# A change to a kernel

A Trainium2 kernel in raw Bass. Each change is traced through the code before it is run; then its result is given, and at the end why.

## The inputs

From the reference program:

~~~python
D_MODEL = 2048
BATCH = 1
SEQ = 256
DEPTH = 1
HEAD_DIM = 64
N_HEADS_SWA = 16
N_KV_SWA = 2
N_HEADS_FOX = 16
WINDOW = 128
BLOCK = 128
D_FF = 5632
CONV_WIDTH = 3
EPS = 1e-6
D_SWA = N_HEADS_SWA * HEAD_DIM
D_KV_SWA = N_KV_SWA * HEAD_DIM
D_FOX = N_HEADS_FOX * HEAD_DIM
D_MIX = D_SWA + D_FOX
D_IN = D_SWA + 2 * D_KV_SWA + 3 * D_FOX + N_HEADS_FOX
CTX_LEN = 256
GRID_W = 64
N_Q_HEADS = D_MODEL // (2 * HEAD_DIM)
N_KV_HEADS = N_Q_HEADS // 4
ATTN_WIDTH = N_Q_HEADS * HEAD_DIM
KV_WIDTH = N_KV_HEADS * HEAD_DIM
POOL_WINDOWS = (2, 4, 8, 16)
POOL_GROUPS = len(POOL_WINDOWS)
POOL_WIDTH = D_MODEL - ATTN_WIDTH
POOL_GROUP_DIM = POOL_WIDTH // POOL_GROUPS
MIX_WIDTH = ATTN_WIDTH + POOL_WIDTH
IN_WIDTH = ATTN_WIDTH + 2 * KV_WIDTH + POOL_WIDTH
D_FF_2 = 4 * D_MODEL
ROPE_BASE = 10000.0
N_MOD = 6
NEG_INF = -1e30
_drawn_inputs = setup_inputs
def setup_inputs(seed=0):
    out = dict(first_inputs(seed))
    for name, value in second_inputs(seed + 1).items():
        if name != "x":
            out[name + "_2"] = value
    return out
def setup_inputs(seed=0):
    import zlib
    import numpy as np
    out = dict(_drawn_inputs(seed))
    spreads = {}
    factors = {'conv_b': 3.515,
     'ctx_2': 6.005,
     'norm_attn_w_2': 8.0,
     'norm_mlp_w_2': 8.0,
     'b_ada_2': 2.928,
     'attn_sink_2': 8.0,
     'pool_scale_2': 4.858,
     'final_norm_w_2': 2.91}
    for name, (base, spread) in spreads.items():
        noise = np.random.default_rng([zlib.crc32(name.encode()), seed]).standard_normal(out[name].shape)
        drawn = base * np.exp(spread * noise) if base else spread * noise
        out[name] = __import__('jax').numpy.asarray(drawn.astype(out[name].dtype))
    for name, factor in factors.items():
        out[name] = (out[name] * factor).astype(out[name].dtype)
    return out
~~~

## The kernel

This version passes the check below. Parts that the changes do not touch are left out, as marked.

~~~python
from contextlib import ExitStack
import numpy as np
import concourse.bass as bass
from concourse import mybir
F32 = mybir.dt.float32
F32R = mybir.dt.float32r
ALU = mybir.AluOpType
ACT = mybir.ActivationFunctionType
AX_X = mybir.AxisListType.X
P = 128
TOK = 256
NB = TOK // P
D = 2048
KT = D // P
DH = 64
SCALE = DH ** -0.5
EPS = 1e-6
N = 512
# ... lines 19 to 21 left out
HEADS = 16
W_IN1 = 4368
QA, KA, VA, QB, KB, VB, FB = 0, 1024, 1152, 1280, 2304, 3328, 4352
FF1 = 5632
GV = N // 2
# ... lines 27 to 30 left out
Q2, K2, V2, U2 = 0, 1024, 1280, 1536
KV2 = 4
FF2 = 8192
GROUPS2 = 4
# ... lines 35 to 42 stand in the diff
C_ID, C_TRI, C_ONE, C_ALI, C_CAU, C_MASK, C_COS, C_SIN, C_END = 0, 128, 256, 384, 768, 1152, 2176, 2304, 2432
PHASES = [("in1", 9, 4), ("out1", 4, 4), ("up1a", 8, 4), ("down1a", 4, 4), ("up1b", 8, 4), ("down1b", 4, 4),
          ("up1c", 6, 4), ("down1c", 4, 3), ("in2", 5, 4), ("out2", 4, 4), ("mlp2", 32, 4)]
FIRST_LOAD, FIRST_EVAC = {}, {}
# ... lines 47 to 82 left out
def build(nc, a):
# ... lines 84 to 90 left out
    KB_ = 1024
# ... lines 92 to 98 left out
    region("ada", 24 * KB_)
    region("tmp", 18 * KB_)
    region("small", nc.sbuf_usable_end - top[0])
    small_at = [at["small"]]
    def place(name, shape, where, off=0, dt=F32):
        return nc.alloc_sbuf_tensor_at(name, shape, dt, offset=at[where] + off)
    def small(name, shape):
        t = nc.alloc_sbuf_tensor_at(name, shape, F32, offset=small_at[0])
        size = 4
        for n in shape[1:]:
            size *= n
        small_at[0] += (size + 31) // 32 * 32
        assert small_at[0] <= nc.sbuf_usable_end
        return t
# ... lines 113 to 115 left out
    h_hi = place("h_hi", [P, KT, TOK], "h", dt=F32R)
    h_lo = place("h_lo", [P, KT, TOK], "h", 16 * KB_, F32R)
    a_hi = place("a_hi", [P, KT, TOK], "act", dt=F32R)
    a_lo = place("a_lo", [P, KT, TOK], "act", 16 * KB_, F32R)
    y = place("y", [P, NB, D], "y")
    x = place("x", [P, NB, D], "x")
# ... lines 122 to 127 stand in the diff
    prod = place("prod", [P, 2, TOK], "tmp", 8 * KB_)
    row = place("row", [P, D], "tmp", 10 * KB_)
    p1 = place("p1", [P, NB, W_IN1], "act")
    sm1 = place("sm1", [P, 4, 3 * P], "y", 4 * KB_)
    pt1 = place("pt1", [P, 4, 3 * P], "y", 10 * KB_)
    slope_id = place("slope_id", [P, HEADS, P], "tmp")
    junk1 = place("junk1", [P, N], "tmp", 15 * KB_)
    assert 2 * W_IN1 * 4 <= (32 + 4) * KB_
    qk1 = place("qk1", [P, 26, TOK], "h")
    tab1 = place("tab1", [P, C_MASK - C_TRI], "h", 26 * KB_)
    cT = place("cT", [P, 3 * P], "h", 30 * KB_)
    TRI, ALI, CAU = 0, C_ALI - C_TRI, C_CAU - C_TRI
    slopes = 2.0 ** (-8.0 * np.arange(1, HEADS + 1) / HEADS)
    p2 = place("p2", [P, NB, W_IN2], "ada")
    c2 = place("c2", [P, NB, N], "ada", 20 * KB_)
    q2t = place("q2t", [P, 8, TOK], "y", 8 * KB_)
    k2t = place("k2t", [P, KV2, 2 * TOK], "act", 8 * KB_)
    sm2 = place("sm2", [P, 4, N], "act", 16 * KB_)
# ... lines 146 to 148 left out
    pool_w = place("pool_w", [P, 4, 2, PG], "h", 16 * KB_)
# ... lines 150 to 156 left out
    junk = place("junk", [P, N], "tmp", 8 * KB_)
    stage = place("stage", [P, 6, P], "y", 4 * KB_)
    ident = small("ident", [P, P])
    gains = small("gains", [P, 120])
    convw = small("convw", [P, 4, CTS])
    bada = small("bada", [P, 96])
    adac = small("adac", [P, 8, KT])
    silu = small("silu", [P, 2, KT])
    comb = small("comb", [P, KT])
    ones_col = small("ones_col", [P, 1])
    ones_again = small("ones_again", [P, 1])
    ssq = small("ssq", [P, 8])
    rstd = small("rstd", [P, 4])
    rstdx = small("rstdx", [P, NB])
    sq = small("sq", [P, NB, 4])
    mx = small("mx", [P, 4, 8])
    nm = small("nm", [P, 4, 8])
    rs = small("rs", [P, 4, 8])
    es = small("es", [P, 4, 8])
    sink1 = small("sink1", [P, HEADS])
    sink2 = small("sink2", [P, HEADS])
    nsink = small("nsink", [P, 2, HEADS])
    bforget = small("bforget", [P, HEADS])
# ... lines 180 to 186 stand in the diff
        return ctx.enter_context(nc.semaphore(name))
    x_in = [sem(f"x_in{g}") for g in range(4)]
    table_in, vec_in, vec2_in, misc_in = sem("table_in"), sem("vec_in"), sem("vec2_in"), sem("misc_in")
    raw_full = [sem(f"raw_full{i}") for i in range(4)]
    hi_ready, lo_ready, step_done = sem("hi_ready"), sem("lo_ready"), sem("step_done")
    bank_evac = sem("bank_evac")
    turned, up_read = sem("turned"), sem("up_read")
    base_ready, tap1, gelu_done, conv_used, a_first, a_ready = (
        sem("base_ready"), sem("tap1"), sem("gelu_done"), sem("conv_used"), sem("a_first"), sem("a_ready"))
    vec_turned, vec2_turned, cols_ready, cols2_ready, silu_e = (
        sem("vec_turned"), sem("vec2_turned"), sem("cols_ready"), sem("cols2_ready"), sem("silu_e"))
    ada_full = [sem("ada_full0"), sem("ada_full1")]
    ada_used, ada_summed, ada_col, ada_zero = sem("ada_used"), sem("ada_summed"), sem("ada_col"), sem("ada_zero")
    squared, mean_ready, root_ready, rstd_ready = sem("squared"), sem("mean_ready"), sem("root_ready"), sem("rstd_ready")
    xn_act, xn_dve, prep_turned, tmp_act, tmp_dve, prep_hi, h_ready = (
        sem("xn_act"), sem("xn_dve"), sem("prep_turned"), sem("tmp_act"), sem("tmp_dve"), sem("prep_hi"), sem("h_ready"))
    x_new = sem("x_new")
    vchain = sem("vchain")
    row_full, x_again, ctx_in, tab1_in, tab2_in, pool_in, final_in = (
        sem("row_full"), sem("x_again"), sem("ctx_in"), sem("tab1_in"), sem("tab2_in"), sem("pool_in"), sem("final_in"))
    y_zero, s_max = sem("y_zero"), sem("s_max")
    z_ready, e_ready, e1_ready, l_ready, lf_ready, c_done, c_ready = (
        sem("z_ready"), sem("e_ready"), sem("e1_ready"), sem("l_ready"), sem("lf_ready"), sem("c_done"), sem("c_ready"))
    slope_ready = sem("slope_ready")
    qk_turned, qk_act, qk_dve = sem("qk_turned"), sem("qk_act"), sem("qk_dve")
    s_ready, es_in, nm_ready, es_ready, p_ready, pt_turned, pt_ready, pt_used, o_evac = (
        sem("s_ready"), sem("es_in"), sem("nm_ready"), sem("es_ready"), sem("p_ready"), sem("pt_turned"),
        sem("pt_ready"), sem("pt_used"), sem("o_evac"))
    dup_ready, rope_done, pooled_mm, pooled_ev, mixed_mm, mixed_hi, mixed_lo = (
# ... lines 216 to 222 stand in the diff
    w_up1 = a["w_up"][0].rearrange("(t p) (two f) -> p t two f", p=P, two=2)
    w_in2, w_out2 = tiles(a["w_in_2"][0]), tiles(a["w_out_2"][0])
    w_up2, w_down2 = tiles(a["w_mlp_up_2"][0]), tiles(a["w_mlp_down_2"][0])
    w_ada = tiles(a["w_ada_2"][0])
# ... lines 227 to 229 left out
    PREP = {"in1": (0, 4), "out1": (4, 4), "up1": (8, 4), "in2": (12, 4), "ctx": (16, 4), "out2": (20, 2), "up2": (22, 4)}
# ... lines 231 to 238 left out
            if 1 <= t <= n:
                gain(t - 1)
            if t >= 2:
                fin(t - 2)
# ... lines 243 to 249 stand in the diff
    @block.sync
    def _(sp):
        for g in range(4):
            if g == 1:
                sp.wait_ge(vec_in, 16 * 9)
            sp.dma_start(x[:, :, g * N:g * N + N], tokens(a["x"])[:, :, g * N:g * N + N]).then_inc(x_in[g], 16)
        def load(l, src, d=0):
            if l >= 4:
                sp.wait_ge(lo_ready, 2 * l - 6 + 2 * d)
            for k in range(2):
                if len(src.shape) == 4:
                    dst, part = raw[:, l % 4, :, GV * k:GV * k + GV], src[:, :, k, :]
                else:
                    rows = slice(STEPK * k, STEPK * k + STEPK)
                    dst, part = raw[:, l % 4, rows, 0:src.shape[2]], src[:, rows, :]
                sp.dma_start(dst, part).then_inc(raw_full[l % 4], 16)
# ... lines 266 to 299 left out
        with sp.Fori(0, GROUPS2) as g:
            for c in range(4):
                chunk(l0 + 4 * c, w_up2, g * (4 * N) + c * N, g * 32)
            for c in range(4):
                for k in range(4):
                    load(l0 + 16 + 4 * c + k,
                         w_down2[:, bass.ds(g * KT + LOADK * k, LOADK), c * N:c * N + N], g * 32)
# ... lines 307 to 311 left out
    def _(pool):
# ... lines 313 to 315 left out
        pool.dma_start(stage[0:96, 5, :], a["b_ada_2"][0].rearrange("(t p) -> t p", p=P)).then_inc(vec2_in, 16)
        pool.wait_ge(x_in[3], 16)
        def ada(run):
            q, first, count = ADA_RUNS[run]
            part, n = ADA_ORDER[q][0], ADA_BASE[run]
# ... lines 321 to 327 stand in the diff
                tile(0, 0, None)
                tile(0, 1, None)
                with pool.Fori(1, count // 2) as t:
                    tile(t, 0, t * 2 - 1)
                    tile(t, 1, t * 2)
            else:
                with pool.Fori(0, count // 2) as t:
                    tile(t, 0, t * 2 + (n - 1))
                    tile(t, 1, t * 2 + n)
        def load_row(src):
            pool.dma_start(row[:], src.broadcast_to([P, D])).then_inc(row_full, 16)
        ada(0)
        pool.wait_ge(bank_evac, FIRST_EVAC["out1"])
        pool.dma_start(tab1[:], a["table"][:, C_TRI:C_MASK]).then_inc(tab1_in, 16)
        ada(1)
        pool.wait_ge(o_evac, 8)
        pool.wait_ge(squared, SQUARED["out1"])
        load_row(a["post_mix_g"])
        ada(2)
        pool.wait_ge(prep_turned, PREP["out1"][0] + 4)
        pool.dma_start(x[:], tokens(a["x"])).then_inc(x_again, 16)
# ... lines 349 to 361 stand in the diff
        pool.dma_start(tab2[:], a["table"][:, C_MASK:C_END]).then_inc(tab2_in, 16)
        pool.wait_ge(bank_evac, FIRST_EVAC["out2"])
        pool.dma_start(pool_a[:], a["pool_table"].rearrange("p b (g t) -> p b g t", g=4)).then_inc(pool_in, 16)
        pool.dma_start(pool_w[:], a["pool_w_2"][0].rearrange("g (c p) d -> p g c d", p=P)).then_inc(pool_in, 16)
        pool.wait_ge(g_stored, 16)
        pool.wait_ge(o_evac, 12)
        pool.wait_ge(mixed_lo, 8)
# ... lines 369 to 377 stand in the diff
        rows = [a["c_2"][0], a["c_ctx_2"], a["pre_mix_g"][0], a["grp_swa_g"][0], a["grp_fox_g"][0], a["pre_ffn_g"][0],
                a["norm_attn_w_2"][0], a["norm_mlp_w_2"][0], a["pool_scale_2"][0]]
        r0 = 0
        for v in rows:
# ... lines 382 to 385 left out
        act.dma_start(sink1[:], a["sinks"].broadcast_to([P, HEADS])).then_inc(misc_in, 16)
        act.dma_start(sink2[:], a["attn_sink_2"].broadcast_to([P, HEADS])).then_inc(misc_in, 16)
        act.dma_start(bforget[:], a["b_forget"].broadcast_to([P, HEADS])).then_inc(misc_in, 16)
# ... lines 389 to 404 left out
        def prep(name, gain, hi, shift=None, pre=None):
            n0, n = PREP[name]
            def scale(g):
# ... lines 408 to 410 left out
                for j in range(2):
                    k = 4 * g + j
                    out = (u_buf, conv)[g % 2][:].rearrange("p a b -> p (a b)")[:, TOK * j:TOK * j + TOK]
                    if gain is None:
                        ins = act.activation(out, tt(g % 2)[:, j, :], ACT.Copy)
                    elif shift is None:
                        ins = act.activation(out, tt(g % 2)[:, j, :], ACT.Copy, scale=gain[:, k:k + 1])
                    else:
                        ins = act.activation(out, tt(g % 2)[:, j, :], ACT.Identity, scale=gain[:, k:k + 1],
                                             bias=shift[:, k:k + 1])
                ins.then_inc(tmp_act, 1)
            def part(g):
# ... lines 423 to 438 left out
        def body(s, d=0, post=None, n=8):
            his(s + 3, 3, d)
            if post:
                post[0]()
            his(s + 6, 1, d)
            if post:
                post[1]()
            his(s + 7, n - 4, d)
# ... lines 447 to 462 left out
        s0 = 2 * FIRST_LOAD["in1"]
# ... lines 464 to 468 left out
        for h in range(HEADS):
            act.activation(slope_id[:, h, :], ident[:], ACT.Copy, scale=float(slopes[h] / SCALE)).then_inc(slope_ready, 1)
# ... lines 471 to 473 left out
        for b in range(NB):
            ins = act.activation(dup1[:, b], twice(p1[:, b, KA:KA + 2 * DH], 2), ACT.Copy)
        ins.then_inc(dup_ready, 1)
# ... lines 477 to 500 left out
        for n in range(2 * HEADS):
# ... lines 502 to 506 left out
            act.activation(pt1[:, n % 4, :], T[:, n % 2, 0:3 * P], ACT.Copy).then_inc(pt_ready, 1)
# ... lines 508 to 515 left out
        s0 = 2 * FIRST_LOAD["out1"]
# ... lines 517 to 531 left out
        def post1(u, tile, du=0, dt=0):
            def taps():
                act.wait_ge(turned, u + 1 + du)
                if u >= 1:
                    act.wait_ge(conv_used, u + du)
                for j in range(CK):
                    t = (tile + j) if j < 2 else (CT1 + tile + j - 2)
                    ins = act.activation(conv[:, j, :], tt(0)[:, j, :], ACT.Identity,
                                         scale=convw[:, 2, bass.ds(t + dt, 1)], bias=convw[:, 3, bass.ds(t + dt, 1)])
                ins.then_inc(base_ready, 1)
            def gelu():
                act.wait_ge(up_read, u + 1 + du)
                act.activation(conv[:, 0:2, :], conv[:, 0:2, :], ACT.Gelu_apprx_tanh).then_inc(gelu_done, 1)
            return taps, gelu
        tile = 0
        for g, n in zip("abc", UPS1):
            s0, u0 = 2 * FIRST_LOAD["up1" + g], UP0["up1" + g]
# ... lines 549 to 571 left out
        s0 = 2 * FIRST_LOAD["in2"]
# ... lines 573 to 579 left out
        for k, col in enumerate((0, N, K2, U2, U2 + N)):
            body(s0 + 8 * k, post=(turned_k, lambda: None) if k == 4 else None)
            evac(lambda b: p2[:, b, col:col + N], (0, 1, 0, 0, 1)[k], s=s0 + 8 * k + 8)
            if k == 2:
                evac(lambda b: c2[:, b, :], 1, s=s0 + 8 * k + 8)
                act.wait_ge(bank_evac, FIRST_EVAC["in2"] + 8)
                for b in range(NB):
                    ins = act.activation(dup2[:, NB + b], twice(c2[:, b, 0:KV2 * DH], KV2), ACT.Copy)
                ins.then_inc(dup_ready, 1)
# ... lines 589 to 609 left out
        for m in range(2 * HEADS):
# ... lines 611 to 614 left out
            act.activation(pt2[:, m % 4, :], T[:, m % 2, :], ACT.Copy).then_inc(pt_ready, 1)
# ... lines 616 to 620 left out
        s0 = 2 * FIRST_LOAD["out2"]
# ... lines 622 to 628 left out
        s0, u0 = 2 * FIRST_LOAD["mlp2"], UP0["mlp2"]
        def post2(u, du):
            def square():
                act.wait_ge(turned, u + 1 + du)
                act.wait_ge(a_ready, u + du)
                act.activation(conv[:], tt(0), ACT.Square).then_inc(up_read, 1)
            return square, lambda: None
        def group2(s, u, d, du, last=False):
            for c in range(4):
                body(s + 8 * c, d, post2(u + c - 1, du) if c else None)
                up_evac(c, s + 8 * c + 8, d, ACT.Relu)
            for c in range(4):
                body(s + 32 + 8 * c, d, None if c else post2(u + 3, du))
                if last and c:
                    new_squares("final")(c - 1)
            if last:
                new_squares("final")(3)
                root("final")
        with act.Fori(0, GROUPS2 - 1) as g:
            group2(s0, u0, g * 64, g * 4)
        group2(s0 + 64 * (GROUPS2 - 1), u0 + 4 * (GROUPS2 - 1), 0, 0, True)
    @block.vector
    def _(dve):
        chain = [0]
        def link(ins):
            chain[0] += 1
            ins.then_inc(vchain, 1)
            dve.wait_ge(vchain, chain[0])
# ... lines 657 to 665 left out
        def ada_op(run, k, d=0, dt=0):
            q, first, _ = ADA_RUNS[run]
            half, n = k % 2, ADA_BASE[run] + k
            dve.wait_ge(ada_full[half], 16 * (n // 2 + 1) + dt * 16)
# ... lines 670 to 676 stand in the diff
        def ada_zeros():
            dve.memset(ada_acc[:], 0.0).then_inc(ada_zero, 1)
        def ada_finish(q):
            dve.wait_ge(ada_summed, q + 1)
            part, bufs = ADA_ORDER[q]
            dve.tensor_tensor(adac[:, part, :], T[:, 3, 0:KT], bada[:, KT * part:KT * part + KT], ALU.add)
            if len(bufs) == 2:
                dve.tensor_tensor(adac[:, 6 + part, :], T[:, 3, KT:2 * KT], bada[:, KT * part:KT * part + KT], ALU.add)
            dve.memset(ones_again[:], 1.0).then_inc(ada_col, 1)
            if q in (1, 2, 3):
                ada_clear(q)
            dve.wait_ge(ada_col, q + 1)
        def ada_clear(q):
            dve.memset(ada_acc[:, 0:min(len(ADA_ORDER[q][1]), 2)], 0.0).then_inc(ada_zero, 1)
            dve.wait_ge(ada_zero, q + 2)
        def root(name, dst, width=D, w=NB):
            k = STAT[name]
            dve.wait_ge(squared, SQUARED[name])
            link(dve.tensor_reduce(ssq[:, 0:w], sq[:].rearrange("p b (h c) -> p (b h) c", c=NB * 4 // w), AX_X, ALU.add))
            dve.tensor_scalar(ssq[:, 0:w], ssq[:, 0:w], 1.0 / width, EPS, ALU.mult, ALU.add).then_inc(mean_ready, 1)
# ... lines 697 to 704 left out
        def prep(name, gain, hi, lo_out, shift=None, pre=None):
            n0, n = PREP[name]
            def scale(g):
# ... lines 708 to 710 left out
                for j in range(2, 4):
                    k = 4 * g + j
                    out = (u_buf, conv)[g % 2][:].rearrange("p a b -> p (a b)")[:, TOK * j:TOK * j + TOK]
                    if gain is None:
                        ins = dve.tensor_copy(out, tt(g % 2)[:, j, :])
                    elif shift is None:
                        ins = dve.tensor_scalar(out, tt(g % 2)[:, j, :], gain[:, k:k + 1], None, ALU.mult)
                    else:
                        ins = dve.tensor_scalar(out, tt(g % 2)[:, j, :], gain[:, k:k + 1], shift[:, k:k + 1],
                                                ALU.mult, ALU.add)
                ins.then_inc(tmp_dve, 1)
# ... lines 722 to 731 left out
        dve.tensor_copy(gains[:], T[:, 3, 0:120]).then_inc(cols_ready, 1)
# ... lines 733 to 742 left out
        s0 = 2 * FIRST_LOAD["in1"]
        with dve.Fori(0, 8) as i:
            for k in range(8):
                lo(s0 + 3 + k, i * 8)
                if k % 2 == 1:
                    half = (k // 2) % 2
                    dve.wait_ge(ada_full[half], 16 + i * 32 + 16 * (k // 4))
                    for c in range(2):
                        ins = dve.scalar_tensor_tensor(out=ada_acc[:, c, half, :], in0=ada_w[:, half, :],
                                                       scalar=silu[:, c, bass.ds(i * 2 + k // 4, 1)],
                                                       in1=ada_acc[:, c, half, :], op0=ALU.mult, op1=ALU.add)
                    ins.then_inc(ada_used, 1)
                    dve.wait_ge(ada_used, i * 4 + k // 2 + 1)
# ... lines 756 to 758 left out
        dve.tensor_copy(bada[:], T[:, 2, 0:96]).then_inc(cols2_ready, 1)
# ... lines 760 to 765 left out
        for b in range(NB):
            ins = dve.tensor_tensor(ct8[:, b, :], p1[:, b, FB:FB + HEADS], bforget[:], ALU.add)
# ... lines 768 to 772 left out
        dve.tensor_scalar(lf[:], lf[:], 1.0, None, ALU.add).then_inc(e1_ready, 1)
# ... lines 774 to 794 left out
        def sinks(n, slot, sink):
            dve.wait_ge(nm_ready, n + 1)
            dve.tensor_tensor(es[:, slot, :].rearrange("p (h b) -> p h b", b=NB), nm[:, slot, :].rearrange("p (h b) -> p h b", b=NB),
                              sink.unsqueeze(2).broadcast_to([P, 4, NB]), ALU.add).then_inc(es_in, 1)
# ... lines 799 to 829 left out
        s0 = 2 * FIRST_LOAD["out1"]
        dve.wait_ge(row_full, 16)
# ... lines 832 to 842 left out
        def residual(name):
            def add(g):
                for b in range(NB):
                    ins = dve.scalar_tensor_tensor(out=x[:, b, g * N:g * N + N], in0=y[:, b, g * N:g * N + N],
                                                   scalar=rstd[:, b:b + 1], in1=x[:, b, g * N:g * N + N],
                                                   op0=ALU.mult, op1=ALU.add)
                ins.then_inc(x_new, 1)
# ... lines 850 to 852 left out
        def body(s, d=0, post=None, n=8, adas=()):
            adas = list(adas)
            for k in range(n):
                lo(s + 3 + k, d)
                if post and k == 2:
                    post[0]()
                elif post and k == 3:
                    post[1]()
                elif not post or k >= 4:
                    left = n - k if not post else n - max(k, 4)
                    for _ in range(-(-len(adas) // left)):
                        ada_op(*adas.pop(0))
        def post1(u, tile, a_tile, du=0, dt=0):
            def taps():
                dve.wait_ge(base_ready, u + 1 + du)
                for tap in (1, 0):
                    k = 2 - tap
                    for j in range(CK):
                        t = (tile + j) if j < 2 else (CT1 + tile + j - 2)
                        ins = dve.scalar_tensor_tensor(out=conv[:, j, k:TOK], in0=tt(0)[:, j, 0:TOK - k],
                                                       scalar=convw[:, tap, bass.ds(t + dt, 1)], in1=conv[:, j, k:TOK],
                                                       op0=ALU.mult, op1=ALU.add)
                    if tap:
                        ins.then_inc(tap1, 1)
                        dve.wait_ge(tap1, u + 1 + du)
                ins.then_inc(up_read, 1)
            def product():
                hi, lo_ = (t[:, bass.ds(a_tile + dt, 2), :] for t in (a_hi, a_lo))
                dve.wait_ge(gelu_done, u + 1 + du)
                dve.tensor_tensor(prod[:], conv[:, 0:2, :], conv[:, 2:4, :], ALU.mult).then_inc(conv_used, 1)
                dve.wait_ge(conv_used, u + 1 + du)
                dve.tensor_copy(hi, prod[:]).then_inc(a_first, 1)
                dve.wait_ge(a_first, u + 1 + du)
                dve.tensor_tensor(lo_, prod[:], hi.bitcast(F32), ALU.subtract).then_inc(a_ready, 1)
            return taps, product
        def down_evac(c, e, d=0):
            dve.wait_ge(step_done, e + d)
            for b in range(NB):
                dve.tensor_tensor(y[:, b, c * N:c * N + N], y[:, b, c * N:c * N + N], G[:, 2 * (c % 2) + b, :],
                                  ALU.add).then_inc(bank_evac, 1)
        def times_row(c):
            dve.wait_ge(squared, SQUARED["up1"] + 2 * c + 2)
            cols = slice(c * N, c * N + N)
            link(dve.tensor_tensor(y[:, :, cols], y[:, :, cols], row[:, cols].unsqueeze(1).broadcast_to([P, NB, N]),
# ... lines 897 to 905 stand in the diff
                body(s0 + 2, n=6, adas=[(run_up, k) for k in range(first)])
            else:
                body(s0, adas=[(run_up, k) for k in range(first)])
            if fin_up is not None:
                ada_finish(fin_up)
            if g == "a":
                dve.wait_ge(y_zero, 2)
            if n == 8:
                with dve.Fori(0, n - 1) as i:
                    body(s0 + 8, i * 8, post1(u0, tile, 0, i, i * 2),
# ... lines 916 to 930 stand in the diff
                        dve.wait_ge(row_full, 32)
                    times_row(c - 1)
        times_row(3)
        root("y2", rstd)
        for g in range(4):
            residual("in2")(g)
        root("in2", rstdx)
        def combine(norm, part):
# ... lines 939 to 945 stand in the diff
        sin = tab2[:, SIN2:SIN2 + 2 * DH].rearrange("p (b r s d) -> p b r s d", b=NB, r=2, s=2)
        def rotate(b, first, heads, done):
            cols = slice(DH * first, DH * (first + heads))
            qk = p2[:, b, cols].rearrange("p (h d) -> p h d", d=DH)
            qk5 = p2[:, b, cols].rearrange("p (h r s d) -> p h r s d", r=2, s=2, d=16)
            rot5 = rot[:, 0:heads, :].rearrange("p h (r s d) -> p h r s d", r=2, s=2)
            for s in range(2):
                ins = dve.tensor_tensor(rot5[:, :, :, s, :], qk5[:, :, :, 1 - s, :],
                                        sin[:, b, :, s, :].unsqueeze(1).broadcast_to([P, heads, 2, 16]), ALU.mult)
            link(ins)
            link(dve.tensor_tensor(qk, qk, cos[:, b, :].unsqueeze(1).broadcast_to([P, heads, DH]), ALU.mult))
            dve.tensor_tensor(qk, qk, rot[:, 0:heads, :], ALU.add).then_inc(rope_done, 1)
# ... lines 958 to 962 left out
        s0 = 2 * FIRST_LOAD["in2"]
# ... lines 964 to 966 left out
        prep("ctx", comb, a_hi, a_lo, adac[:, 6, :], scale_rows(y, y, lambda g: rstd[:, 1:2]))
# ... lines 968 to 974 left out
        for b in range(NB):
            ins = dve.tensor_copy(dup2[:, b], twice(p2[:, b, K2:K2 + KV2 * DH], KV2))
        ins.then_inc(dup_ready, 1)
# ... lines 978 to 1003 left out
        s0 = 2 * FIRST_LOAD["out2"]
        dve.wait_ge(row_full, 48)
        for c in range(4):
# ... lines 1007 to 1009 left out
            for b in range(NB):
                dve.tensor_tensor(y[:, b, cols], G[:, 2 * (c % 2) + b, :], row[:, cols], ALU.mult).then_inc(bank_evac, 1)
            dve.wait_ge(bank_evac, FIRST_EVAC["out2"] + 2 * c + 2)
            dve.tensor_tensor(x[:, :, cols], x[:, :, cols], y[:, :, cols], ALU.add).then_inc(x_new, 1)
# ... lines 1014 to 1016 left out
        prep("up2", comb, h_hi, h_lo, adac[:, 3, :], scale_rows(x, y))
        def post2(u, c, du):
            def split():
                dve.wait_ge(up_read, u + 1 + du)
                dve.tensor_copy(a_hi[:, 4 * c:4 * c + 4, :], conv[:]).then_inc(a_first, 1)
                dve.wait_ge(a_first, u + 1 + du)
# ... lines 1023 to 1031 stand in the diff
                if last:
                    cols = slice(c * N, c * N + N)
                    dve.wait_ge(bank_evac, FIRST_EVAC["mlp2"] + 16 * GROUPS2 - 8 + 2 * c + 2)
# ... lines 1035 to 1046 stand in the diff
            cols = slice(g * N, g * N + N)
            for b in range(NB):
                ins = dve.scalar_tensor_tensor(out=y[:, b, cols], in0=x[:, b, cols], scalar=rstdx[:, b:b + 1],
                                               in1=final_row[:, cols], op0=ALU.mult, op1=ALU.mult)
            ins.then_inc(out_ready, 1)
    @block.tensor
    def _(pe):
        def step(s, parity, acts, kt, first, last, ready=None, d=0, width=N):
            pe.wait_ge(hi_ready, s + 1 + d)
            pe.wait_ge(lo_ready, s + 1 + d)
            if ready is not None:
                pe.wait_ge(*ready)
            for j in range(STEPK):
                wh, wl = w_hi[:, s % 4, j, 0:width], w_lo[:, s % 4, j, 0:width]
                for n, (hi, lo) in enumerate(acts):
                    for b in range(NB):
                        out = G[:, 2 * (parity if n == 0 else 1) + b, 0:width]
                        ah, al = hi[:, kt + j, b * P:b * P + P], lo[:, kt + j, b * P:b * P + P]
                        f, l = first and j == 0, last and j == STEPK - 1
                        pe.matmul(out, ah, wh, start=f, stop=False)
                        pe.matmul(out, ah, wl, start=False, stop=False)
                        mm = pe.matmul(out, al, wh, start=False, stop=l)
            mm.then_inc(step_done, 1)
        def steps(s, k0, k1, parity, acts, ready, e=None, d=0, de=0, per=8, width=N):
            if k0 == 0 and e is not None and not (isinstance(e, int) and e <= 0):
                pe.wait_ge(bank_evac, e + de)
            for k in range(k0, k1):
                step(s + k, parity, acts, STEPK * k, k == 0, k == per - 1, ready(k), d, width)
# ... lines 1075 to 1077 left out
        H, A = [(h_hi, h_lo)], [(a_hi, a_lo)]
        def turn_prep(name, src, waits=()):
            n0, n = PREP[name]
            for g in range(n):
# ... lines 1082 to 1091 left out
                for j in range(4):
                    for b in range(NB):
                        mm = pe.transpose(tt(g % 2)[:, j, b * P:b * P + P], src[:, b, (4 * g + j) * P:(4 * g + j + 1) * P],
                                          ident[:])
                mm.then_inc(prep_turned, 1)
        def ada_sum(q):
            pe.wait_ge(ada_used, ADA_END[q])
            if q >= 1:
                pe.wait_ge(ada_col, q)
            for c, acc in enumerate(accs(q)):
                for t in range(KT):
                    mm = pe.matmul(T[:, 3, KT * c + t:KT * c + t + 1], acc[:, t // 8, (t % 8) * P:(t % 8 + 1) * P], ones_col[:],
                                   start=True, stop=True)
            mm.then_inc(ada_summed, 1)
        pe.wait_ge(table_in, 16)
        pe.wait_ge(vec_in, 16 * 9)
        pe.transpose(T[:, 3, 0:120], stage[0:120, 0, :], ident[0:120, 0:120]).then_inc(vec_turned, 1)
        pe.wait_ge(cols_ready, 1)
        turn_prep("in1", x)
        s0, r = 2 * FIRST_LOAD["in1"], prepped("in1")
# ... lines 1112 to 1120 left out
        pe.transpose(T[:, 2, 0:96], stage[0:96, 5, :], ident[0:96, 0:96]).then_inc(vec2_turned, 1)
        ada_sum(0)
        pe.wait_ge(ada_col, 1)
        QK = ([QA + P * t for t in range(8)] + [-1, -2] + [QB + P * t for t in range(8)]
              + [KB + P * t for t in range(8)])
        for g in range(7):
# ... lines 1127 to 1135 left out
            for j, col in enumerate(QK[4 * g:4 * g + 4]):
                for b in range(NB):
                    src = p1[:, b, col:col + P] if col >= 0 else dup1[:, b, -1 - col].rearrange("p a d -> p (a d)")
                    mm = pe.transpose(tt(g % 2)[:, j, b * P:b * P + P], src, ident[:])
            mm.then_inc(qk_turned, 1)
# ... lines 1141 to 1144 left out
        def scores1(n):
# ... lines 1146 to 1156 left out
            for blk, (c0, w) in enumerate(((0, P), (P, 2 * P))):
                mm = pe.matmul(bank[:, c0:c0 + w], qk1[rows, q, P * blk:P * blk + P], qk1[rows, k, 0:w],
                               start=False, stop=blk == NB - 1)
            mm.then_inc(s_ready, 1)
        def turn_p(n, src, width):
# ... lines 1162 to 1164 left out
            for j in range(width // P):
                mm = pe.transpose(T[:, n % 2, P * j:P * j + P], src[:, P * j:P * j + P], ident[:])
            mm.then_inc(pt_turned, 1)
# ... lines 1168 to 1192 left out
        s0, e0, r = 2 * FIRST_LOAD["out1"], FIRST_EVAC["out1"], prepped("out1")
        with pe.Fori(0, 2) as i:
            for c in range(2):
                steps(s0 + 8 * c, 0, 8, c, H, r, e0 + 2 * (c - 1), i * 16, i * 4)
        turn_prep("up1", x)
        def turn_up(u, e, d=0, du=0, de=0):
            pe.wait_ge(bank_evac, e + de)
            if u >= 1:
                pe.wait_ge(up_read, u + du)
            for j in range(CK):
# ... lines 1203 to 1209 stand in the diff
            def ready(k, u0=u0):
                return a_ready, u0 + k + 1
            def up_pair(s, e, u, d, de, du, tail=False, finish=None):
                for c in range(2):
                    steps(s + 8 * c, 2, 8, c, H, r, d=d)
                    if tail and c == 1:
                        steps(sd, 0, 2, 0, A, ready, ed - 2, per=per)
                    else:
                        steps(s + 8 * c + 8, 0, 2, 1 - c, H, r, e + 2 * c, d, de)
                    turn_up(u + c, e + 2 * c + 2, d, du, de)
                    if c == 0 and finish is not None:
                        ada_sum(finish)
            steps(s0, 0, 2, 0, H, r, e0 - 2 if g != "a" else e0)
# ... lines 1223 to 1226 left out
            up_pair(s0, e0, u0, 0, 0, 0, finish=fin_up)
            with pe.Fori(0, n // 2 - 2) as i:
                up_pair(s0 + 16, e0 + 4, u0 + 2, i * 16, i * 4, i * 2)
            up_pair(s0 + 8 * n - 16, e0 + 2 * n - 4, u0 + n - 2, 0, 0, 0, tail=True)
            for c in range(4):
# ... lines 1232 to 1241 stand in the diff
        for k in range(2):
            steps(s0 + 8 * k, 0, 8, k, H, r, e0 + 2 * (k - 1))
        turn_prep("ctx", y)
        pe.wait_ge(bank_evac, e0 + 4)
        for k in range(8):
            step(s0 + 16 + k, 0, H + A, STEPK * k, k == 0, k == 7, (h_ready, PREP["ctx"][0] + k // 2 + 1))
        def turn_qk(g):
            pe.wait_ge(qk_act, 7 + g - 1)
            pe.wait_ge(qk_dve, 6 + g - 1)
            for j in range(4):
                for b in range(NB):
# ... lines 1253 to 1258 left out
                    mm = pe.transpose(out, src, ident[:])
            mm.then_inc(qk_turned, 1)
        steps(s0 + 24, 0, 8, 0, H, r, e0 + 6)
# ... lines 1262 to 1269 left out
        pe.wait_ge(bank_evac, e0 + 10)
# ... lines 1271 to 1282 left out
        def pv2(m):
# ... lines 1284 to 1289 left out
            for j in range(4):
                v = p2[:, j, V2 + kv:V2 + kv + DH] if j < 2 else c2[:, j - 2, 256 + kv:256 + kv + DH]
                mm = pe.matmul(T[:, 2 + b % 2, at_:at_ + DH], pt2[:, m % 4, P * j:P * j + P], v, start=j == 0, stop=j == 3)
            mm.then_inc(pt_used, 1)
# ... lines 1294 to 1296 left out
        for g in range(4):
            for c in range(2):
                for b in range(NB):
                    mm = pe.matmul(G[:, g, TOK * c:TOK * c + TOK], p2[:, b, U2 + PG * g + P * c:U2 + PG * g + P * c + P],
                                   pool_a[:, b, g, :], start=b == 0, stop=b == NB - 1)
            mm.then_inc(pooled_mm, 1)
        pe.wait_ge(pooled_ev, 4)
        for j in range(8):
# ... lines 1305 to 1307 left out
            for c in range(2):
                mm = pe.matmul(G[:, j % 4, 0:TOK], pool_w[:, g, c, P * dt:P * dt + P], pooled[:, 2 * g + c, :],
                               start=c == 0, stop=c == 1)
            mm.then_inc(mixed_mm, 1)
# ... lines 1312 to 1314 left out
        s0, e0, n0 = 2 * FIRST_LOAD["out2"], FIRST_EVAC["out2"], PREP["out2"][0]
        def r(k):
            return h_ready, n0 + min(k // 2, 1) + 1
        with pe.Fori(0, 2) as i:
# ... lines 1319 to 1339 stand in the diff
         "w_ada_2", "b_ada_2", "w_in_2", "attn_sink_2", "pool_w_2", "pool_scale_2", "w_out_2", "w_mlp_up_2",
         "w_mlp_down_2", "final_norm_w_2"]
def kernel(**inputs):
    import concourse.bacc as bacc
# ... lines 1344 to 1347 left out
    for name, value in [(n, inputs[n]) for n in NAMES] + [("table", table), ("pool_table", pool_table)]:
        value = np.ascontiguousarray(value)
        arrays["in_" + name] = value
        aps[name] = nc.dram_tensor("in_" + name, value.shape, mybir.dt.from_np(value.dtype), kind="ExternalInput").ap()
    aps["out"] = nc.dram_tensor("out", (1, TOK, D), F32, kind="ExternalOutput").ap()
# ... lines 1353 to 1355 left out
~~~

## The check

Each version is built for the chip and then run in the instruction-level simulator with its race detector on. The run must end, and the outputs must be finite and agree with the reference within bounds. A version can fail by a data race, a semaphore race, a deadlock, NaN or inf, wrong values, a read of memory that it has not written, or a refusal by the build. The simulator fills memory that was never written with NaN and refuses most reads of bytes that still belong to an earlier tile.

## Change 1, to the kernel above

~~~diff
--- before.py
+++ after.py
@@ -35,8 +35,9 @@
 WINDOWS = (2, 4, 8, 16)
 PG = 256
 ADA_HALF = 1024
-ADA_ORDER = ((0, (0, 1)), (5, (0,)), (2, (0,)), (3, (0,)), (1, (1, 2)), (4, (0,)))
+ADA_ORDER = ((0, (0, 1)), (2, (0,)), (3, (0,)), (4, (0,)), (1, (1, 2)), (5, (0,)))
 ADA_RUNS = ((0, 0, 32), (1, 0, 16), (1, 16, 16), (2, 0, 32), (4, 0, 16), (3, 0, 32), (4, 16, 16), (5, 0, 32))
+ADA_LAST = len(ADA_RUNS) - 1
 ADA_BASE = [sum(r[2] for r in ADA_RUNS[:n]) for n in range(len(ADA_RUNS))]
 ADA_END = [max(b + r[2] for b, r in zip(ADA_BASE, ADA_RUNS) if r[0] == q) for q in range(len(ADA_ORDER))]
 NEG = -1e30
@@ -122,6 +123,8 @@
     o1 = place("o1", [P, NB, D], "x")
     ada_w = place("ada_w", [P, 2, ADA_HALF], "ada")
     ada_acc = place("ada_acc", [P, 2, 2, ADA_HALF], "ada", 8 * KB_)
+    ada_w5 = place("ada_w5", [P, 2, ADA_HALF], "ada", 8 * KB_)
+    ada_acc5 = place("ada_acc5", [P, 2, ADA_HALF], "ada", 16 * KB_)
     ada_third = place("ada_third", [P, 2, ADA_HALF], "tmp", 10 * KB_)
     u_buf = place("u_buf", [P, NB, N], "tmp")
     conv = place("conv", [P, CK, TOK], "tmp", 4 * KB_)
@@ -180,7 +183,7 @@
     z = small("z", [P, NB, HEADS])
     lf = small("lf", [P, NB, HEADS])
     ct8 = small("ct8", [P, NB, HEADS])
-    grow = small("grow", [16, 2, P])
+    grow = small("grow", [16, P])
     G = ctx.enter_context(nc.psum_tensor("G", [P, 4, N], F32))
     T = ctx.enter_context(nc.psum_tensor("T", [P, 4, N], F32))
     def sem(name):
@@ -216,7 +219,8 @@
         sem("dup_ready"), sem("rope_done"), sem("pooled_mm"), sem("pooled_ev"), sem("mixed_mm"), sem("mixed_hi"), sem("mixed_lo"))
     g_turned, g_copied, g_stored = sem("g_turned"), sem("g_copied"), sem("g_stored")
     out_ready, out_stored = sem("out_ready"), sem("out_stored")
-    ada_rows = nc.dram_tensor("ada_rows", (2, D), F32, kind="Internal").ap()
+    row_summed, row_added = sem("row_summed"), sem("row_added")
+    ada_rows = nc.dram_tensor("ada_rows", (1, D), F32, kind="Internal").ap()
     def tiles(w):
         return w.rearrange("(t p) n -> p t n", p=P)
     w_in1, w_out1, w_down1 = tiles(a["w_in"][0]), tiles(a["w_out"][0]), tiles(a["w_down"][0])
@@ -243,7 +247,11 @@
     def twice(src, n):
         return src.rearrange("p (g d) -> p g d", d=DH).unsqueeze(2).broadcast_to([P, n, 2, DH])
     def accs(q):
+        if q == ADA_RUNS[ADA_LAST][0]:
+            return [ada_acc5[:]]
         return [ada_third[:] if i == 2 else ada_acc[:, i] for i in ADA_ORDER[q][1]]
+    def ada_tiles(run):
+        return ada_w5 if run == ADA_LAST else ada_w
     def tt(pair):
         return T[:, 2 * pair:2 * pair + 2, :].rearrange("p a (j n) -> p (a j) n", n=TOK)
     block = ctx.enter_context(nc.Block())
@@ -321,7 +329,7 @@
             def tile(t, half, wait):
                 if wait is not None:
                     pool.wait_ge(ada_used, wait)
-                pool.dma_start(ada_w[:, half, :],
+                pool.dma_start(ada_tiles(run)[:, half, :],
                                w_ada[:, bass.ds(t + first // 2, 1), part * D + half * ADA_HALF:part * D + (half + 1) * ADA_HALF]
                                .rearrange("p a n -> p (a n)")).then_inc(ada_full[half], 16)
             if run == 0:
@@ -349,13 +357,12 @@
         pool.wait_ge(x_new, X_NEW["up1"] + 4)
         pool.memset(y[:], 0.0).then_inc(y_zero, 1)
         pool.memset(ada_third[:], 0.0).then_inc(y_zero, 1)
-        for run in range(3, 7):
+        for run in range(3, ADA_LAST):
             ada(run)
-        ada(7)
         pool.wait_ge(ada_col, 5)
         load_row(a["post_ffn_g"])
         pool.wait_ge(g_copied, 1)
-        pool.dma_start(ada_rows.rearrange("r (t p) -> t r p", p=P), grow[:]).then_inc(g_stored, 16)
+        pool.dma_start(ada_rows.rearrange("r (t p) -> t (r p)", p=P), grow[:]).then_inc(g_stored, 16)
         pool.wait_ge(h_ready, PREP["in2"][0] + 4)
         pool.dma_start(y[:], tokens(a["ctx_2"])).then_inc(ctx_in, 16)
         pool.wait_ge(h_ready, PREP["ctx"][0] + 4)
@@ -369,9 +376,11 @@
         load_row(ada_rows[0:1, :])
         pool.dma_start(final_row[:], a["final_norm_w_2"].rearrange("(a n) -> a n", a=1).broadcast_to([P, D])).then_inc(final_in, 16)
         pool.wait_ge(bank_evac, FIRST_EVAC["mlp2"])
-        load_row(ada_rows[1:2, :])
+        load_row(a["b_ada_2"][:, 5 * D:6 * D])
+        pool.memset(ada_acc5[:], 0.0).then_inc(y_zero, 1)
         pool.wait_ge(prep_turned, PREP["up2"][0] + 4)
         pool.memset(y[:], 0.0).then_inc(y_zero, 1)
+        ada(ADA_LAST)
     @block.scalar
     def _(act):
         act.dma_start(ident[:], a["table"][:, C_ID:C_ID + P]).then_inc(table_in, 16)
@@ -670,7 +679,7 @@
             if n:
                 dve.wait_ge(ada_used, n + d)
             for c, acc in enumerate(accs(q)):
-                ins = dve.scalar_tensor_tensor(out=acc[:, half, :], in0=ada_w[:, half, :],
+                ins = dve.scalar_tensor_tensor(out=acc[:, half, :], in0=ada_tiles(run)[:, half, :],
                                                scalar=silu[:, c, bass.ds(dt + (first + k) // 2, 1)],
                                                in1=acc[:, half, :], op0=ALU.mult, op1=ALU.add)
             ins.then_inc(ada_used, 1)
@@ -897,9 +906,9 @@
                                    ALU.mult))
         tile = 0
         for g, n, run_up, run_down, fin_up, fin_down in (("a", 8, 3, 4, None, 2), ("b", 8, 5, 6, None, 3),
-                                                         ("c", 6, 7, None, 4, 5)):
+                                                         ("c", 6, None, None, 4, None)):
             s0, u0 = 2 * FIRST_LOAD["up1" + g], UP0["up1" + g]
-            first, each = (4, 4) if n == 8 else (7, 5)
+            first, each = (4, 4) if n == 8 else (0, 0)
             if g == "a":
                 los(s0 + 3, 2)
                 ada_finish(1)
@@ -916,15 +925,14 @@
                          adas=[(run_up, first + k, i * each, i * (each // 2)) for k in range(each)])
             else:
                 for c in range(1, n):
-                    body(s0 + 8 * c, 0, post1(u0 + c - 1, tile + 2 * c - 2, 2 * c - 2),
-                         adas=[(run_up, first + each * (c - 1) + k) for k in range(each)])
+                    body(s0 + 8 * c, 0, post1(u0 + c - 1, tile + 2 * c - 2, 2 * c - 2))
             tile += 2 * n
             s0, per = 2 * FIRST_LOAD["down1" + g], 8 if n == 8 else 6
             for c in range(4):
                 body(s0 + per * c, 0, post1(u0 + n - 1, tile - 2, 2 * n - 2) if c == 0 else None, per,
                      adas=[(run_down, 4 * c + k) for k in range(4)] if run_down is not None else ())
                 down_evac(c, s0 + per * c + per)
-                if c == 0:
+                if c == 0 and fin_down is not None:
                     ada_finish(fin_down)
                 if n == 6 and c:
                     if c == 1:
@@ -939,7 +947,7 @@
             link(dve.tensor_scalar(comb[:], adac[:, part, :], 1.0, None, ALU.add))
             link(dve.tensor_tensor(comb[:], comb[:], gains[:, norm:norm + KT], ALU.mult))
         dve.wait_ge(g_turned, 1)
-        dve.tensor_copy(grow[:].rearrange("t r p -> t (r p)"), T[0:16, 3, 0:2 * P]).then_inc(g_copied, 1)
+        dve.tensor_copy(grow[:], T[0:16, 3, 0:P]).then_inc(g_copied, 1)
         combine(NORM_A, 1)
         prep("in2", comb, h_hi, h_lo, adac[:, 0, :], scale_rows(x, y))
         cos = tab2[:, COS2:COS2 + 2 * DH].rearrange("p (b d) -> p b d", b=NB)
@@ -1023,9 +1031,12 @@
                 dve.tensor_tensor(a_lo[:, 4 * c:4 * c + 4, :], conv[:], a_hi[:, 4 * c:4 * c + 4, :].bitcast(F32),
                                   ALU.subtract).then_inc(a_ready, 1)
             return lambda: None, split
-        def group2(s, u, d, du, last=False):
+        def group2(s, u, d, du, first=0, dk=0, dt=0, last=False):
             for c in range(4):
-                body(s + 8 * c, d, post2(u + c - 1, c - 1, du) if c else None)
+                body(s + 8 * c, d, post2(u + c - 1, c - 1, du) if c else None,
+                     adas=[(ADA_LAST, first + 2 * c + k, dk, dt) for k in range(2)])
+            if last:
+                g_row()
             for c in range(4):
                 body(s + 32 + 8 * c, d, None if c else post2(u + 3, 3, du))
                 down_evac(c, s + 32 + 8 * c + 8, d)
@@ -1035,12 +1046,17 @@
                     link(dve.tensor_tensor(y[:, :, cols], y[:, :, cols],
                                            row[:, cols].unsqueeze(1).broadcast_to([P, NB, N]), ALU.mult))
                     dve.tensor_tensor(x[:, :, cols], x[:, :, cols], y[:, :, cols], ALU.add).then_inc(x_new, 1)
+        def g_row():
+            dve.wait_ge(row_full, 64)
+            for c in range(4):
+                dve.wait_ge(row_summed, c + 1)
+                link(dve.tensor_tensor(row[:, c * N:c * N + N], row[:, c * N:c * N + N], T[:, 2 + c % 2, :], ALU.add))
+                dve.memset(ones_again[:], 1.0).then_inc(row_added, 1)
         s0, u0 = 2 * FIRST_LOAD["mlp2"], UP0["mlp2"]
-        dve.wait_ge(y_zero, 3)
+        dve.wait_ge(y_zero, 4)
         with dve.Fori(0, GROUPS2 - 1) as g:
-            group2(s0, u0, g * 64, g * 4)
-        dve.wait_ge(row_full, 64)
-        group2(s0 + 64 * (GROUPS2 - 1), u0 + 4 * (GROUPS2 - 1), 0, 0, True)
+            group2(s0, u0, g * 64, g * 4, 0, g * 8, g * 4)
+        group2(s0 + 64 * (GROUPS2 - 1), u0 + 4 * (GROUPS2 - 1), 0, 0, 8 * (GROUPS2 - 1), last=True)
         root("final", rstdx)
         dve.wait_ge(final_in, 16)
         for g in range(4):
@@ -1203,7 +1219,7 @@
                 for b in range(NB):
                     mm = pe.transpose(tt(0)[:, j, b * P:b * P + P], u_buf[:, b, P * j:P * j + P], ident[:])
             mm.then_inc(turned, 1)
-        for g, n, fin_up, fin_down in (("a", 8, None, 2), ("b", 8, None, 3), ("c", 6, 4, 5)):
+        for g, n, fin_up, fin_down in (("a", 8, None, 2), ("b", 8, None, 3), ("c", 6, 4, None)):
             s0, e0, u0, r = 2 * FIRST_LOAD["up1" + g], FIRST_EVAC["up1" + g], UP0["up1" + g], prepped("up1")
             sd, ed = 2 * FIRST_LOAD["down1" + g], FIRST_EVAC["down1" + g]
             per = 8 if n == 8 else 6
@@ -1232,10 +1248,8 @@
                 steps(sd + per * c, 2 if c == 0 else 0, per, c % 2, A, ready, ed + 2 * (c - 1), per=per)
                 if c == 0 and fin_down is not None:
                     ada_sum(fin_down)
-        pe.wait_ge(ada_col, 6)
-        for n, part in enumerate((2, 5)):
-            mm = pe.transpose(T[0:KT, 3, P * n:P * n + P], adac[:, part, :], ident[:])
-        mm.then_inc(g_turned, 1)
+        pe.wait_ge(ada_col, 5)
+        pe.transpose(T[0:KT, 3, 0:P], adac[:, 2, :], ident[:]).then_inc(g_turned, 1)
         pe.wait_ge(g_copied, 1)
         turn_prep("in2", y)
         s0, e0, r = 2 * FIRST_LOAD["in2"], FIRST_EVAC["in2"], prepped("in2")
@@ -1319,21 +1333,32 @@
             for c in range(2):
                 steps(s0 + 8 * c, 0, 8, c, H, r, e0 + 2 * (c - 1), i * 16, i * 4)
         turn_prep("up2", y)
+        def row_sum():
+            pe.wait_ge(ada_used, ADA_END[ADA_RUNS[ADA_LAST][0]])
+            for c in range(4):
+                if c >= 2:
+                    pe.wait_ge(row_added, c - 1)
+                pe.matmul(T[:, 2 + c % 2, :], ones_col[:].broadcast_to([P, P]), ada_acc5[:, c // 2, c % 2 * N:c % 2 * N + N],
+                          start=True, stop=True).then_inc(row_summed, 1)
         s0, e0, u0, r = 2 * FIRST_LOAD["mlp2"], FIRST_EVAC["mlp2"], UP0["mlp2"], prepped("up2")
-        with pe.Fori(0, GROUPS2) as g:
-            d, de, du = g * 64, g * 16, g * 4
+        def group2(s, e, u, d=0, de=0, du=0, last=False):
             def ready(k):
-                return a_ready, u0 + k // 2 + 1 + du
-            steps(s0, 0, 2, 0, H, r, e0 - 2, d, de)
+                return a_ready, u + k // 2 + 1 + du
+            steps(s, 0, 2, 0, H, r, e - 2, d, de)
             for c in range(4):
-                steps(s0 + 8 * c, 2, 8, c % 2, H, r, d=d)
+                steps(s + 8 * c, 2, 8, c % 2, H, r, d=d)
                 if c < 3:
-                    steps(s0 + 8 * c + 8, 0, 2, (c + 1) % 2, H, r, e0 + 2 * c, d, de)
+                    steps(s + 8 * c + 8, 0, 2, (c + 1) % 2, H, r, e + 2 * c, d, de)
                 else:
-                    steps(s0 + 32, 0, 2, 0, A, ready, e0 + 6, d, de)
-                turn_up(u0 + c, e0 + 2 * c + 2, d, du, de)
+                    steps(s + 32, 0, 2, 0, A, ready, e + 6, d, de)
+                turn_up(u + c, e + 2 * c + 2, d, du, de)
             for c in range(4):
-                steps(s0 + 32 + 8 * c, 2 if c == 0 else 0, 8, c % 2, A, ready, e0 + 8 + 2 * (c - 1), d, de)
+                if c == 1 and last:
+                    row_sum()
+                steps(s + 32 + 8 * c, 2 if c == 0 else 0, 8, c % 2, A, ready, e + 8 + 2 * (c - 1), d, de)
+        with pe.Fori(0, GROUPS2 - 1) as g:
+            group2(s0, e0, u0, g * 64, g * 16, g * 4)
+        group2(s0 + 64 * (GROUPS2 - 1), e0 + 16 * (GROUPS2 - 1), u0 + 4 * (GROUPS2 - 1), last=True)
     ctx.close()
 NAMES = ["x", "pre_mix_g", "w_in", "b_forget", "sinks", "grp_swa_g", "grp_fox_g", "w_out", "post_mix_g", "pre_ffn_g",
          "w_up", "conv_w", "conv_b", "w_down", "post_ffn_g", "c_2", "ctx_2", "c_ctx_2", "norm_attn_w_2", "norm_mlp_w_2",
~~~

### Trace

1. The diff, hunk by hunk.
 - `ADA_ORDER` is permuted and `ADA_LAST` = 7 is added.
 - `ada_w5` is placed at ada+8 KiB and `ada_acc5` at ada+16 KiB.
 - `grow` shrinks to [16, P], `ada_rows` to (1, D), and the semaphores `row_summed` and `row_added` appear.
 - `accs` and `ada_tiles` select the new buffers for run 7.
 - Pool: runs 3 to 6 stay where they were. Run 7 moves behind the `up2` prep, together with a b_ada row load and a memset of `ada_acc5`.
 - DVE: `ada_op` reads `ada_tiles(run)`. Phase c loses its ada work and `ada_finish(5)`. `group2` gains ada ops and `g_row`, and `y_zero` is awaited at 4.
 - PE: there is one g transpose, a new `row_sum`, and the last group of mlp2 is peeled.

2. Order table. Bases are 0, 32, 48, 64, 96, 112, 144, 160, so `ADA_END` is 32, 64, 96, 144, 160, 192. Does q=4 still use buffers (1, 2)? Yes, with part 1. Parts 2, 3 and 4 now come from q=1, 2 and 3, each with buffer 0, which `ada_clear` zeroes after q=1, 2 and 3. PE waits `ada_col` 5 before transposing part 2, and q=1 finished in phase a. This closes.

3. Space. `ada_w5` is 2·1024·4 = 8 KiB, at 8 to 16 KiB. `ada_acc5` is 8 KiB, at 16 to 24 KiB, which is exactly the end of the region. Both overlay `p2` and `c2`. Pool writes them after `bank_evac >= FIRST_EVAC["mlp2"]`. Every out2 evacuation has landed by then, and PE ran the pooling reads of `p2` earlier. The placement of `final_row` is left out.

4. The `grow` path. The transpose writes T[0:16, 3, 0:128], the copy takes it to `grow`, and the DMA view is `t (r p)` with r = 1. Can a size-1 axis of another stride be merged? `w_ada[:, bass.ds(...,1), ...]` with `"p a n -> p (a n)"` merges the same kind of axis in passing code. The shapes are [16,128] on both sides.

5. Row counts. Loads bring `row_full` to 16, 32, 48 and 64, and the b_ada load is the fourth. It waits for the last out2 read of `row`. `y_zero` reaches y 1, third 2, acc5 3, y 4, and DVE waits 4, so `ada_acc5` is zeroed before its first read.

6. Run 7 handshake. Pool's `tile(t,0)` waits `ada_used` 2t+159, and `tile(t,1)` waits 2t+160. At g=0, DVE's k=0 waits `ada_full[0]` 16·81, met by the 81st tile of that half, and `ada_used` 160. At g=2, k=5 waits full 16·(82+1)+128 = 16·91, which is tile t=10 (80+11). Its `silu` column is 8+2 = 10. In the last group k runs 24..31, ending at full 16·96 and `ada_used` 192. `body` issues both ops: at k=0,1 when there is no post, and at k=4,5 otherwise. This closes.

7. Phase c of up1. `first, each = (0, 0)` gives an empty ada list, so `run_up` None is never used. `ada_finish(4)` needs `ada_sum(4)`, whose 160 uses were reached in down1b. `ada_sum(5)` is gone on PE and its finish is gone on DVE, so the two match.

8. `row_sum` operands. `ones_col` broadcast to [P,P] is the stationary operand and [P,512] of `ada_acc5` is the moving one. The output is one full bank, T 2 or 3, and each matmul has start=True. `tt(0)` uses only T 0 and 1. For c>=2, `row_added` >= c-1 protects the reuse of a bank. The increment sits on a memset behind `link`, which has already waited for the add. No bank conflict shows.

9. Where does each engine reach this exchange? DVE's `group2` with last=True runs four up bodies, then `if last: g_row()`, then the down bodies. `g_row` does `dve.wait_ge(row_summed, c + 1)`, starting with 1.
 On PE, the down loop is `if c == 1 and last: row_sum()` ahead of the steps of column c. The c=0 steps, `steps(s + 32, 2, 8, ...)`, therefore come before the first `row_summed` increment.

10. Can PE finish those c=0 steps while DVE stands in `g_row`? Take s as the first step of the last group.
 The DVE up bodies call `lo(s + 8c + 3 + k)`. The last one, c=3, covers s+27..s+34, so the low parts exist only through step s+34.
 PE `step(s')` waits `lo_ready >= s'+1`. Steps s+32 and s+33 ran ahead of `turn_up`, and s+34 passes. Step s+35 needs `lo_ready` s+36, whose `lo(s+35)` is k=0 of DVE's first down body, after `g_row`.

11. Is there a second source? `ready(k)` waits `a_ready >= u + k//2 + 1`. At k=6 it needs u+4, which comes from `post2(u + 3, 3, du)`. That too sits in the first down body, behind `g_row`. Even if low parts ran further ahead, PE would stop at step s+38.
 `lo` and `split` are DVE instructions on one in-order queue, and the Trainium skill describes the Vector queue as strict FIFO. TensorE's pull-ahead covers weight loads only, with matmuls staying in program order, so `row_sum` cannot pass step s+35.

12. The cycle: DVE waits `row_summed` 1; PE reaches that matmul only after step s+39; PE stands at s+35 waiting for `lo_ready` s+36; DVE increments that only after `g_row`. The only increment of `row_summed` printed is in `row_sum`. Real timing does not matter.

13. Weighing. The buffers, counts and row arithmetic hold in the printed lines. The circular wait in the last mlp2 group is certain on every schedule and comes before any final output. The forecast is a hang, with DVE in `g_row` and PE at the fourth step of the first down column.

Verdict before the run: it deadlocks (chance of passing: 3 in 100).

### Result

The version deadlocked.

~~~text
DeadlockException: Deadlock detected!
simulate(): machine quiescent with 18 timeline(s) still parked — deadlock:
  core 0 I-16112: parked on SemWait { wait: SyncWait { sync_type: semaphore, id: 113, ant_name: Some("lo_ready"), wait_mode: sem_ge_imm, wait_value: Some(668), wait_reg: None }, receive_overhead_ns: 12 }
  core 0 I-16569: parked on SemWait { wait: SyncWait { sync_type: semaphore, id: 96, ant_name: Some("barrier_Pool_Activation_PE_DVE_SP_gather"), wait_mode: sem_ge_imm, wait_value: Some(4), wait_reg: None }, receive_overhead_ns: 8 }
  core 0 I-16686: parked on SemWait { wait: SyncWait { sync_type: semaphore, id: 113, ant_name: Some("lo_ready"), wait_mode: sem_ge_reg, wait_value: None, wait_reg: Some("SP_tmp_1044") }, receive_overhead_ns: 0 }
  core 0 I-4272: parked on SemWait { wait: SyncWait { sync_type: semaphore, id: 114, ant_name: Some("step_done"), wait_mode: sem_ge_imm, wait_value: Some(668), wait_reg: None }, receive_overhead_ns: 8 }
  core 0 I-7017: parked on SemWait { wait: SyncWait { sync_type: semaphore, id: 189, ant_name: Some("row_summed"), wait_mode: sem_ge_imm, wait_value: Some(1), wait_reg: None }, receive_overhead_ns: 7 }
[cut]
~~~

## Trying a fix

Steps 9 to 12 found it. With s = 632, `lo_ready` 668 is PE's wait at step s+35, and `row_summed` 1 is DVE's in `g_row`. `row_sum` must precede the first down column's remaining steps, so that `g_row` can keep its place.

~~~diff
--- before.py
+++ after.py
@@ -1354,5 +1354,5 @@
                 turn_up(u + c, e + 2 * c + 2, d, du, de)
             for c in range(4):
-                if c == 1 and last:
+                if c == 0 and last:
                     row_sum()
                 steps(s + 32 + 8 * c, 2 if c == 0 else 0, 8, c % 2, A, ready, e + 8 + 2 * (c - 1), d, de)
~~~

PE now issues `row_sum` right after `turn_up(u + 3)`. Its wait for `ada_used` 192 is met inside DVE's last up body, whose remaining low parts likely need only steps PE has already run. `g_row` then answers with `row_added`, and both go on. T banks 2 and 3 are free since the `up2` prep. The row arithmetic and the broadcast ones operand run for the first time, and hidden placements leave some risk. Chance of passing: 88 in 100.

The patched version passed the check.

The run confirms that `row_sum()` at `c == 0` ends the circular wait and that the outputs agree within the check's bounds; it was not run on a chip. The patch cures the fault. PE now holds its remaining column-0 steps until `row_added` reaches 2. The claim that `row_sum` must precede all of those steps was too strict: it had to precede only step s+35, since the parked wait for `lo_ready` 668 shows PE already past step s+34. Moving `g_row()` between DVE's first down body and `down_evac` is another place, untested. What `lo` waits for was a guess at left-out lines.

## Why change 1 failed

Each in-order queue waited for an increment that lay behind the other queue's wait. The Trainium skill gives a strict FIFO for VectorE and program order for matmuls, so a chip would hang too. Before the change no such exchange stood here: the row came through `ada_rows[1:2, :]`, and DVE waited only for Pool's `row_full` 64 ahead of the last group.

The trace in hindsight. Steps 9 to 12 decided it. `PHASES` counts 220 loads before `mlp2`, so s = 2·220 + 192 = 632, and the two parked waits match.

Step 1 is false in one place: run 7 moves behind the `up2` prep "together with a b_ada row load and a memset of `ada_acc5`". Those two lines stand before `pool.wait_ge(prep_turned, PREP["up2"][0] + 4)`; only the memset of y and `ada(ADA_LAST)` follow it. Step 3 is false where it says that both new buffers overlay `p2` and `c2`: `c2` starts at 20 KiB of the region, so `ada_w5`, at 8 to 16 KiB, does not reach it, and only `ada_acc5` does. The verdict rests on neither.

The patched version passes with the ada counts, the single-row `grow` path, the broadcast `ones_col` operand and the overlay unchanged, which settles those doubts for the check. Step 3 left the placement of `final_row` open.

To carry over. When a wait on another engine is inserted into an in-order queue, check that the other engine reaches its increment without needing, directly or through a third engine, anything that stands behind the wait. In a software-pipelined loop, compute for this the last step that the waiting engine has already fed.
